# A change to a kernel

A Trainium2 kernel in Tile. Each change is traced through the code before it is run; then its result is given, and at the end why.

## The inputs

From the reference program:

~~~python
D_MODEL = 2048
BATCH = 1
SEQ = 1024
DEPTH = 1
DEC_BATCH = 8
DEC_SEQ = 8
PAST_LEN = 8192
PAGE_SIZE = 128
C_CONV = D_MODEL // 4
CONV_K = 31
DN_HEAD_DIM = 128
DN_HEADS = D_MODEL // 256
DN_WIDTH = DN_HEADS * DN_HEAD_DIM
DN_CONV_K = 4
DN_CHUNK = 64
MEM_HEADS = 4
MEM_HEAD_DIM = D_MODEL // 16
MEM_WIDTH = MEM_HEADS * MEM_HEAD_DIM
MEM_TOKENS = 256
MIX_WIDTH = C_CONV + DN_WIDTH + MEM_WIDTH
IN_SPLIT_SIZES = (C_CONV, C_CONV, C_CONV, 3 * DN_WIDTH, DN_WIDTH, DN_HEADS, DN_HEADS, MEM_WIDTH, MEM_WIDTH)
N_IN = 3 * C_CONV + 4 * DN_WIDTH + 2 * DN_HEADS + 2 * MEM_WIDTH
DEEPNORM_ALPHA = (2 * DEPTH) ** 0.25
DEEPNORM_BETA = (8 * DEPTH) ** -0.25
LN_EPS = 1e-5
NORM_EPS = 1e-6
kernel_name = "hymba_conformer_gdn_memory_step"
_first_inputs = setup_inputs
_narrow_inputs = setup_inputs
~~~

The reference program's inputs, by name, type and shape:

~~~text
x_prompt: float32 [1, 1024, 2048]
x_sample: float32 [8, 8, 2048]
mem_prompt: float32 [1, 256, 2048]
state_conv: float32 [1, 8, 30, 512]
state_qkv_conv: float32 [1, 8, 3, 3072]
state_delta: float32 [1, 8, 8, 128, 128]
cache_mem_k: float32 [1, 8, 256, 4, 128]
cache_mem_v: float32 [1, 8, 256, 4, 128]
w_in: float32 [1, 2048, 6672]
conv_w: float32 [1, 31, 512]
conv_b: float32 [1, 512]
conv_ln_g: float32 [1, 512]
conv_ln_b: float32 [1, 512]
qkv_conv_w: float32 [1, 4, 3072]
a_log: float32 [1, 8]
dt_bias: float32 [1, 8]
delta_norm_w: float32 [1, 128]
w_mem_k: float32 [1, 2048, 512]
w_mem_v: float32 [1, 2048, 512]
w_out: float32 [1, 2048, 2048]
ln_g: float32 [1, 2048]
ln_b: float32 [1, 2048]
~~~

## The kernel

This version passes the check below. Parts that the changes do not touch are left out, as marked.

~~~python
from collections import deque
from contextlib import ExitStack
import concourse.bass as bass
import concourse.tile as tile
from concourse import mybir
from concourse._compat import with_exitstack
F32 = mybir.dt.float32
F32R = mybir.dt.float32r
AF = mybir.ActivationFunctionType
ALU = mybir.AluOpType
AX = mybir.AxisListType
PSUM = bass.MemoryType.PSUM
DRAM = bass.MemoryType.DRAM
P = 128
KT = 16
NH = 8
DEPTH = 1
ALPHA = (2 * DEPTH) ** 0.25
LN_EPS = 1e-5
NORM_EPS = 1e-6
QSCALE = 128 ** -0.5
NTOK = (576, 512)
BANKS = (((0, 288), (288, 288)), ((0, 512),))
COL_GLU_A, COL_GLU_B, COL_CGATE = 0, 4, 8
COL_Q, COL_K, COL_V, COL_DGATE = 12, 20, 28, 36
COL_MQ, COL_MGATE = 44, 48
def ct_order():
    order = []
    for h in range(NH):
        order += [COL_K + h, COL_Q + h, COL_V + h, COL_DGATE + h]
    for j in range(4):
        order += [COL_GLU_A + j, COL_GLU_B + j]
    order += [COL_CGATE + j for j in range(4)]
    order += [COL_MQ + j for j in range(4)]
    order += [COL_MGATE + j for j in range(4)]
    return order
TRACK = dict(W=set(), T5=set(), Z=set(), U=set(), X=set())
class Model:
    def __init__(self):
        self.clk = dict(PE=0.0, ACT=0.0, DVE=0.0, POOL=0.0, SP=0.0, DMA=0.0)
        self.rt = {}
    @staticmethod
    def key(x):
        return getattr(x, "tensor", x).name
    def ready(self, tiles):
        return max([self.rt.get(self.key(t), 0.0) for t in tiles], default=0.0)
    def run(self, eng, cost, out, ins):
        t = max(self.clk[eng], self.ready(ins))
        end = t + cost
        self.clk[eng] = end
        for o in out:
            k = self.key(o)
            self.rt[k] = max(self.rt.get(k, 0.0), end + 150)
def _free(x):
    n = 1
    for d in x.shape[1:]:
        n *= d
    return n
class Proxy:
    def __init__(self, model, name, eng):
        self._m, self._n, self._e = model, name, eng
    def __getattr__(self, op):
        fn = getattr(self._e, op)
        m, name = self._m, self._n
        def call(**kw):
            r = fn(**kw)
            out = kw["out"]
            ins = [v for k, v in kw.items() if k != "out" and k != "accum_out" and hasattr(v, "shape")]
            outs = [out] + ([kw["accum_out"]] if "accum_out" in kw else [])
            n = _free(out)
            if op == "dma_start":
                m.clk["SP"] = t = max(m.clk["SP"] + 100, m.ready(ins))
                d = max(m.clk["DMA"], t) + n * out.shape[0] * 4 / 360.0
                m.clk["DMA"] = d
                for o in outs:
                    m.rt[m.key(o)] = d + 2200
                return r
            if name == "PE":
                if op == "transpose":
                    c = 109 if n > 64 else 56
                else:
                    c = n / 2.4 + 3 if kw["rhs"].dtype == F32R else max(n / 0.6, 110)
            elif name == "ACT":
                c = 100 + 0.83 * n + sum(93 for k in ("bias", "scale") if hasattr(kw.get(k), "shape"))
# ... lines 85 to 93 left out
class Side:
    def __init__(self, model):
        self.q = []
        self.m = model
    def add(self, g):
        self.q.append([g, ()])
    def tick(self, budget=1100, n=6, rounds=3):
        m = self.m
        done = 0
        t0 = m.clk["PE"]
        for rnd in range(rounds):
            for e in list(self.q):
                if done >= n or m.clk["PE"] - t0 >= budget:
                    return done
                if rnd and e[1] != "R":
                    continue
                if e[1] != "R" and m.ready(e[1]) > m.clk["PE"]:
                    continue
                try:
                    r = next(e[0])
                except StopIteration:
                    self.q.remove(e)
                    done += 1
                    continue
                if r == "B":
                    e[1] = ()
                    continue
                e[1] = r if isinstance(r, tuple) or r == "R" else ()
                if r != "R":
                    done += 1
        return done
    def drain(self, cond):
        idle = 0
        while cond():
            if self.tick() == 0:
                self.m.clk["PE"] += 200
                idle += 1
                if idle > 5000:
                    raise RuntimeError("side work stuck")
@with_exitstack
def hybrid_step(ctx, tc, I, O):
    nc = tc.nc
    md = Model()
    act, dve, pool, pe, sp = (
        Proxy(md, n, e)
        for n, e in (("ACT", nc.scalar), ("DVE", nc.vector), ("POOL", nc.gpsimd), ("PE", nc.tensor), ("SP", nc.sync))
    )
    xp = ctx.enter_context(tc.tile_pool(name="xp", bufs=1))
    rawp = ctx.enter_context(tc.tile_pool(name="rawp", bufs=5))
    wp = ctx.enter_context(tc.tile_pool(name="wp", bufs=4))
    psm = ctx.enter_context(tc.tile_pool(name="psm", bufs=3, space=PSUM))
    pss = ctx.enter_context(tc.tile_pool(name="pss", bufs=5, space=PSUM))
    drp = ctx.enter_context(tc.tile_pool(name="drp", bufs=1, space=DRAM))
    sctx = ExitStack()
    cst = sctx.enter_context(tc.tile_pool(name="cst", bufs=1))
    wk = sctx.enter_context(tc.tile_pool(name="wk", bufs=1))
    ctx.enter_context(tc.manual_schedule())
    NW, NX, NU, N5, NZ = 21, 2, 2, 13, 10
    uid = [0]
    def nm(s, cls=None):
        uid[0] += 1
        if cls:
            TRACK[cls].add(f"{s}{uid[0]}")
        return f"{s}{uid[0]}"
    def W(shape, dt=F32, name="w"):
        return wk.tile(shape, dt, tag="W", bufs=NW, name=nm(name, "W"))
    def T5(shape, dt=F32, name="t"):
        return wk.tile(shape, dt, tag="T5", bufs=N5, name=nm(name, "T5"))
    def Z(shape, name="z"):
        return wk.tile(shape, F32, tag="Z", bufs=NZ, name=nm(name, "Z"))
    live = [0]
    freed = [0.0] * 5
    def getps(name="ps"):
        while live[0] >= 5 or min(freed) > md.clk["PE"]:
            yield "B"
        freed.remove(min(freed))
        live[0] += 1
        return pss.tile([P, 512], F32, tag="s", name=nm(name))
    def relps(n=1):
        live[0] -= n
        freed.extend([max(md.clk["ACT"], md.clk["DVE"]) + 100] * n)
    side = Side(md)
    mixd = [[drp.tile([P, NTOK[p]], F32, name=f"mx{p}_{k}") for k in range(KT)] for p in range(2)]
    written = set()
    order = ct_order()
    def wsrc(ap):
        f = ap.rearrange("p k c -> p (k c)")
        return [("w", f[:, 0:1024], 1024), ("w", f[:, 1024:2048], 1024)]
    wcol = [wsrc(I["wt"][c]) for c in order]
    wmk, wmv = ([x for i in range(4) for x in wsrc(I[n][i])] for n in ("wmk", "wmv"))
    wo = [x for cb in range(4) for i in range(4) for x in wsrc(I["wo"][cb, i])]
    xa = [("xA", I["xa"][:, k, :], 576) for k in range(KT)]
    xb = [("xB", I["xb"][:, 2 * i:2 * i + 2, :].rearrange("p k t -> p (k t)"), 1024) for i in range(8)]
    ma = [("m0", (0, k, 1), 576) for k in range(KT)]
    mb = [("m1", (1, 2 * i, 2), 1024) for i in range(8)]
    seq = xa[:1] + wcol[0][:1] + xa[1:8] + wcol[0][1:] + xa[8:]
    for t in range(1, 52):
        if t == 44:
            for i in range(8):
                seq += [wmk[i], wmv[i]]
        seq += wcol[t]
    seq += xb[:4] + wcol[0][:1] + xb[4:6] + wcol[0][1:] + xb[6:]
    for t in range(1, 52):
        seq += wcol[t]
    seq += ma[:8] + wo[:1] + ma[8:12] + wo[1:2] + ma[12:] + wo[2:27]
    seq += mb[:2] + wo[27:29] + mb[2:4] + wo[29:31] + mb[4:6] + wo[31:] + wo[:1] + mb[6:] + wo[1:]
    loaded = deque()
    nload = [0]
    outst = [0]
    def load_more():
        while outst[0] < 5 and nload[0] < len(seq):
            kind, src, n = seq[nload[0]]
            t = rawp.tile([P, 1024], F32, tag="raw", name=nm("raw"))
            if kind[0] == "m":
                p, k0, nk = src
                w = NTOK[p]
                for i in range(nk):
                    assert (p, k0 + i) in written
                    sp.dma_start(out=t[:, i * w:(i + 1) * w], in_=mixd[p][k0 + i])
            else:
                sp.dma_start(out=t[:, :n], in_=src)
            loaded.append((kind, t))
            nload[0] += 1
            outst[0] += 1
    def take_x(kind):
        for i, (k, t) in enumerate(loaded):
            if k == kind:
                del loaded[i]
                return t
        raise RuntimeError("x not loaded")
    def done_raw():
        outst[0] -= 1
        load_more()
    ready = deque()
    cur = [None, 0]
    nsplit = [0]
    def split_quarter():
# ... lines 231 to 236 left out
        hi = wp.tile([P, 512], F32R, tag="wh", name=nm("wh"))
        lo = wp.tile([P, 512], F32R, tag="wl", name=nm("wl"))
        act.copy(out=hi, in_=s)
# ... lines 240 to 248 left out
    def ensure(n):
        while len(ready) < n:
            if not split_quarter():
                return
    def cvec(name, shape, src):
        t = cst.tile(shape, F32, name=name)
        sp.dma_start(out=t, in_=src)
        return t
    wbd = wk.tile([P, KT, 16], F32, tag="W", bufs=NW, name="wbd")
    sp.dma_start(out=wbd, in_=I["wbd"])
# ... lines 259 to 265 left out
    wbr = cst.tile([P, KT, 32], F32R, name="wbr")
    act.copy(out=wbr[:, :, 0:16], in_=wbd)
    dve.tensor_tensor(out=wbr[:, :, 16:32], in0=wbd, in1=wbr[:, :, 0:16].bitcast(F32), op=ALU.subtract)
    ident = cst.tile([P, P], F32, name="ident")
    ones = cst.tile([P, P], F32, name="ones")
    triu = cst.tile([P, P], F32, name="triu")
    tril = cst.tile([P, P], F32, name="tril")
    trilr = cst.tile([P, P], F32R, name="trilr")
    bl8r = cst.tile([64, 64], F32R, name="bl8r")
    bu8 = cst.tile([64, 64], F32, name="bu8")
    bl8 = cst.tile([64, 64], F32, name="bl8")
    blk8 = cst.tile([64, 64], F32, name="blk8")
    LV = (1, 2, 4)
    mlev = {s: cst.tile([64, 64], F32, name=f"mlev{s}") for s in LV}
    x0 = cst.tile([P, 4, 32], F32, name="x0")
    ubuf = [cst.tile([P, 4, P], F32, name=f"ubuf{i}") for i in range(3)]
    rbuf = [cst.tile([64, 4, 64], F32, name=f"rbuf{i}") for i in range(2)]
    powc = cst.tile([P, 8], F32, name="powc")
    nc.gpsimd.memset(ones, 1.0)
    nc.gpsimd.memset(powc[:, 0:4], -0.5)
    nc.gpsimd.memset(powc[:, 4:8], 0.5)
    def sel(out, in_, base, pattern, cm, fill=0.0):
        pool.affine_select(out=out, in_=in_, compare_op=ALU.is_ge, fill=fill, base=base, pattern=pattern,
                           channel_multiplier=cm)
# ... lines 290 to 293 left out
    def block(out, in_, s, n):
        o = out.rearrange("p (b t) -> p b t", t=s)
        i = in_.rearrange("p (b t) -> p b t", t=s)
        sel(o, i, 0, [[-s, n // s], [0, s]], 1)
        sel(o, o, s - 1, [[s, n // s], [0, s]], -1)
# ... lines 299 to 305 left out
    for s in LV:
        b2 = W([64, 64], name="b2")
        block(b2, ones[0:64, 0:64], 2 * s, 64)
        pool.tensor_tensor(out=mlev[s], in0=b2, in1=prev, op=ALU.subtract)
        pool.tensor_tensor(out=mlev[s], in0=mlev[s], in1=ups, op=ALU.mult)
        prev = b2
    for q in range(4):
        xq = W([P, 32, 16], name="xq")
        nc.gpsimd.memset(xq, 1.0)
        sel(xq, xq, -q, [[1, 32], [32, 16]], -4)
        sel(xq, xq, q, [[-1, 32], [-32, 16]], 4)
        dve.tensor_reduce(out=x0[:, q, :], in_=xq, axis=AX.X, op=ALU.add)
    for t in ubuf + rbuf:
        nc.gpsimd.memset(t, 0.0)
    nunit = [0]
    mbfree = [1]
    nea = cst.tile([P, NH], F32, name="nea")
    act.activation(out=nea, in_=alog, func=AF.Exp)
    pool.tensor_scalar(out=nea, in0=nea, scalar1=-1.0, scalar2=0.0, op0=ALU.mult, op1=ALU.add)
    qctx = cst.tile([P, 24, 3], F32, name="qctx")
    qpo = cst.tile([P, 24, 3], F32, name="qpo")
    uctx = cst.tile([P, 4, 30], F32, name="uctx")
    mkd = drp.tile([2, P, 512], F32, name="mkd")
    mem = {}
    Sst = [None] * NH
    def bc(m, n=4):
        return m.unsqueeze(1).to_broadcast([m.shape[0], n, m.shape[1]])
    def bl(z, n, w):
        return z.unsqueeze(2).to_broadcast([z.shape[0], n, w])
    gates = [None, None]
    def gen_gates(p, psl):
# ... lines 337 to 355 left out
        GT = cst.tile([P, 6, 40], F32, name=f"GT{p}")
        def G(i):
            return GT[:, i, :].rearrange("p (c h) -> p c h", h=NH)
# ... lines 359 to 361 left out
        x, nx, ex, t1, d, l1, r1, mx = (tmp[:, i] for i in range(8))
# ... lines 363 to 372 left out
        dve.reciprocal(out=r1, in_=d)
# ... lines 374 to 378 left out
        gh = cst.tile([P, 40], F32R, name=f"gh{p}")
        gl = cst.tile([P, 40], F32, name=f"gl{p}")
        gf = GT[:, 1, :]
        act.copy(out=gh, in_=gf)
# ... lines 383 to 397 left out
        if p == 0:
            egs = cst.tile([P, 8, 8], F32, name="egs")
# ... lines 400 to 408 left out
        gates[p] = dict(beta=beta, eg=eg, neg=neg, ed=ed, egl=egl, gh=gh.rearrange("p (c h) -> p c h", h=NH),
                        gl=gl.rearrange("p (c h) -> p c h", h=NH), egs=egs)
    def transposes(ps, src, n=4, rows=P, cols=P):
        for c in range(n):
            pe.transpose(out=ps[0:cols, c * rows:(c + 1) * rows], in_=src[:, c * cols:(c + 1) * cols],
                         identity=ident[0:rows, 0:rows])
    def g3(ps, n=4, w=P):
        return ps[:, 0:n * w].rearrange("p (c n) -> p c n", c=n)
    def put_mixed(p, k, m):
        yield (m,)
        sp.dma_start(out=mixd[p][k], in_=m)
        written.add((p, k))
    def evac_qkv(p, ci, psl):
        xr = wk.tile([P, 603], F32, tag="X", bufs=NX, name=nm("xr", "X"))
        xs = xr[:, 515:603].rearrange("p (b t) -> p b t", t=11)
        if p == 0:
            nc.gpsimd.memset(xr[:, 0:3], 0.0)
            act.copy(out=xr[:, 3:291], in_=psl[0][:, 0:288])
            act.copy(out=xr[:, 291:515], in_=psl[1][:, 0:224])
            act.copy(out=xs[:, :, 3:11], in_=psl[1][:, 224:288].rearrange("p (b t) -> p b t", t=8))
            pool.tensor_copy(out=xs[:, :, 0:3], in_=scx[:, ci, :].rearrange("p (b t) -> p b t", t=3))
            pool.tensor_copy(out=qctx[:, ci, :], in_=xr[:, 512:515])
            pool.tensor_copy(out=scx[:, ci, :].rearrange("p (b t) -> p b t", t=3), in_=xs[:, :, 8:11])
        else:
            pool.tensor_copy(out=xr[:, 0:3], in_=qctx[:, ci, :])
            act.copy(out=xr[:, 3:515], in_=psl[0])
            pool.tensor_copy(out=qpo[:, ci, :], in_=xr[:, 512:515])
        return xr, xs
    def gen_conv4(p, ci, xr, xs, u, key):
        acc = W([P, NTOK[p]], name="cv")
        dve.tensor_scalar(out=acc[:, 0:512], in0=xr[:, 0:512], scalar1=qcw[:, ci, 0:1], scalar2=None, op0=ALU.mult)
# ... lines 440 to 457 left out
    def gen_k(u):
# ... lines 459 to 485 left out
        D = W([P, 4, P], name="D")
# ... lines 487 to 490 left out
        dve.reciprocal(out=rk, in_=ss)
# ... lines 492 to 505 left out
        Y = W([P, 4, P], name="Y")
# ... lines 507 to 510 left out
        ysc = drp.tile([4, 4, 32, 32], F32, tag="ysc", bufs=3, name=nm("ysc"))
        xsc = drp.tile([4, 4, 32, 32], F32, tag="xsc", bufs=3, name=nm("xsc"))
# ... lines 513 to 519 left out
        mb = wk.tile([P, 32, 32], F32, tag="MB", bufs=1, name=nm("mb"))
        for g in range(8):
            sp.dma_start(out=mb[g:P:8], in_=ysc.rearrange("c b j i -> (c b) j i"))
        X = T5([P, 4, 32], name="X")
# ... lines 524 to 534 left out
        sp.dma_start(out=xsc.rearrange("c b (g q) i -> (c b g) (q i)", g=8), in_=X.rearrange("p q i -> p (q i)"))
        Uc = T5([P, 4, 32], name="Uc")
        sp.dma_start(out=Uc, in_=xsc.rearrange("c b j i -> (b j) c i"))
# ... lines 538 to 540 left out
        U = ubuf[n % 3]
        R = rbuf[n % 2]
# ... lines 543 to 578 left out
        act.copy(out=P6[64:128], in_=ps[64:128, 0:256].rearrange("p (c n) -> p c n", c=4))
# ... lines 580 to 586 left out
    def gen_q(u):
# ... lines 588 to 596 left out
        A = W([P, 4, P], name="A")
# ... lines 598 to 612 left out
    def gen_v(u):
        while "ok_v" not in u or "sg" not in u:
            yield "B"
        yield (u["vT"],)
        psV = yield from getps()
        transposes(psV, u["vT"])
        vs = W([P, 4, P], name="vs")
        for c in range(4):
            act.activation(out=vs[:, c, :], in_=psV[:, c * P:(c + 1) * P], func=AF.Identity, scale=u["sg"][:, c:c + 1])
        relps()
        u["vs"] = vs
        u["ok_V"] = True
    def gen_chain(u):
# ... lines 626 to 631 left out
        for c in range(4):
            cs = slice(c * P, (c + 1) * P)
            S = Sst[h]
# ... lines 635 to 657 left out
            Sn = wk.tile([P, P], F32, tag="S", bufs=NH + 2, name=nm("S"))
# ... lines 659 to 695 left out
    def gen_s(u):
# ... lines 697 to 723 left out
        dve.reciprocal(out=z[:, 1:2], in_=z[:, 0:1])
        B = z[:, 2:3]
# ... lines 726 to 737 left out
        D = T5([64, 64], name="Ds")
        act.activation(out=D, in_=ps[0:64, 0:64], func=AF.Exp)
        YA = T5([64, 2, 64], name="YAs")
        Y, A = YA[:, 0, :], YA[:, 1, :]
# ... lines 742 to 748 left out
        UR = T5([64, 2, 64], name="URs")
        U, R = UR[:, 0, :], UR[:, 1, :]
# ... lines 751 to 757 left out
        YP = T5([64, 2, 64], name="YPs")
# ... lines 759 to 826 left out
    def gen_cgroup(p, j, a_sb, psl):
        st = convst[p]
# ... lines 829 to 838 left out
        u = wk.tile([P, 846], F32, tag="U", bufs=NU, name=nm("u", "U"))
# ... lines 840 to 856 left out
        sp.dma_start(out=O["conv_s"][:, j, :] if p == 0 else O["conv_p"][:, j, :], in_=so)
# ... lines 858 to 861 left out
        for t in range(31):
# ... lines 863 to 865 left out
            if t == 0:
                dve.tensor_scalar(out=hc[:, 0:512], in0=u[:, 0:512], scalar1=w, scalar2=cvc[:, j, 31:32], op0=ALU.mult,
                                  op1=ALU.add)
                if p == 0:
                    dve.tensor_scalar(out=hs, in0=us[:, :, 0:8], scalar1=w, scalar2=cvc[:, j, 31:32], op0=ALU.mult,
                                      op1=ALU.add)
            else:
                dve.scalar_tensor_tensor(out=hc[:, 0:512], in0=u[:, t:t + 512], scalar=w, in1=hc[:, 0:512],
                                         op0=ALU.mult, op1=ALU.add)
                if p == 0:
                    dve.scalar_tensor_tensor(out=hs, in0=us[:, :, t:t + 8], scalar=w, in1=hs, op0=ALU.mult,
                                             op1=ALU.add)
            yield
        st["hc", j] = hc
        st["nconv"] = j + 1
    def lnmean(p, tiles):
        nt = NTOK[p]
        s = W([P, nt], name="lsum")
        pool.tensor_tensor(out=s, in0=tiles[0], in1=tiles[1], op=ALU.add)
        yield
        pool.tensor_tensor(out=s, in0=s, in1=tiles[2], op=ALU.add)
        yield
        pool.tensor_tensor(out=s, in0=s, in1=tiles[3], op=ALU.add)
        yield (s,)
        out = []
        for (o, n) in BANKS[p]:
            ps = yield from getps()
            pe.matmul(out=ps[:, 0:n], lhsT=ones, rhs=s[:, o:o + n], start=True, stop=True)
            out.append(ps)
        return out
    def gen_cln(p):
        st = convst[p]
# ... lines 898 to 916 left out
        rs = W([P, nt], name="rstd")
# ... lines 918 to 934 left out
    memst = [dict(), dict()]
    def softmax(sc, n, rows):
        z = Z([rows, 8], name="smz")
        mx, nm_, sm, rc = (z[:, 2 * i:2 * i + n] for i in range(4))
# ... lines 939 to 944 left out
        dve.reciprocal(out=rc, in_=sm)
# ... lines 946 to 948 left out
    def gen_att(p, h, mq):
        st = memst[p]
# ... lines 951 to 953 left out
        PT = [W([P, 4, P], name="PT") for _ in range(2)]
# ... lines 955 to 974 left out
        om = W([P, NTOK[p]], name="om")
# ... lines 976 to 980 left out
        act.copy(out=om[:, 0:512], in_=ps)
        relps()
        if p == 0:
# ... lines 984 to 1020 left out
            relps()
        st["natt"] = h + 1
        while ("g", h) not in st:
            yield "B"
        dve.tensor_tensor(out=om, in0=om, in1=st["g", h], op=ALU.mult)
        yield from put_mixed(p, 12 + h, om)
    xh, xl = [None] * KT, [None] * KT
    def split_x(k, src, n, first=False):
        xh[k] = xp.tile([P, n], F32R, tag=f"xh{k}", name=nm("xh"))
        xl[k] = xp.tile([P, n], F32R, tag=f"xl{k}", name=nm("xl"))
        act.copy(out=xh[k], in_=src)
        dve.tensor_tensor(out=xl[k], in0=src, in1=xh[k].bitcast(F32), op=ALU.subtract)
    def mm3(out, wh, wl, k, sl, first, last):
        pe.matmul(out=out, lhsT=wh, rhs=xh[k][:, sl], start=first, stop=False)
        pe.matmul(out=out, lhsT=wh, rhs=xl[k][:, sl], start=False, stop=False)
        pe.matmul(out=out, lhsT=wl, rhs=xh[k][:, sl], start=False, stop=last)
# ... lines 1037 to 1039 left out
    def finish(p, t, psl):
        c = order[t]
        nt = NTOK[p]
        def gate(c0, st_set):
            s = W([P, nt], name="sgate")
            for (o, n), ps in zip(BANKS[p], psl):
                act.activation(out=s[:, o:o + n], in_=ps[:, 0:n], func=AF.Silu)
            st_set(s)
        if COL_Q <= c < COL_DGATE:
            ci = c - COL_Q
            h = ci % 8
            key = "qkv"[ci // 8]
            if (p, h) not in units:
                side.drain(lambda: inflight[0] >= 3)
                inflight[0] += 1
                u = dict(p=p, h=h)
                units[p, h] = u
                if p == 0:
                    u["kqs"] = T5([P, 2, 64], name="kqs")
                    u["vs_T"] = T5([P, 64], name="vsT")
            u = units[p, h]
            xr, xs = evac_qkv(p, ci, psl)
            side.add(gen_conv4(p, ci, xr, xs, u, key))
            side.add({"k": gen_k, "q": gen_q, "v": gen_v}[key](u))
            if key == "v":
                if p == 0:
                    side.add(gen_s(u))
                side.add(gen_chain(u))
        elif COL_DGATE <= c < COL_MQ:
            u = units[p, c - COL_DGATE]
            gate(c, lambda s: u.__setitem__("sgate", s))
        elif c < COL_GLU_B:
            a = W([P, nt], name="a")
            for (o, n), ps in zip(BANKS[p], psl):
                act.copy(out=a[:, o:o + n], in_=ps[:, 0:n])
            hold["a", c] = a
        elif c < COL_CGATE:
            j = c - COL_GLU_B
            side.add(gen_cgroup(p, j, hold.pop(("a", j)), psl))
            if j == 3:
                side.add(gen_cln(p))
        elif c < COL_Q:
            gate(c, lambda s: convst[p].__setitem__(("g", c - COL_CGATE), s))
        elif c < COL_MGATE:
            mq = W([P, nt], name="mq")
            for (o, n), ps in zip(BANKS[p], psl):
                act.copy(out=mq[:, o:o + n], in_=ps[:, 0:n])
            side.add(gen_att(p, c - COL_MQ, mq))
        else:
            gate(c, lambda s: memst[p].__setitem__(("g", c - COL_MGATE), s))
    def gemm(p, t, prev_fin, xhook=None):
        psl = [None] * len(BANKS[p])
        for q in range(4):
            ensure(1)
            wh, wl = ready.popleft()
            ensure(2)
            for bi, (o, n) in enumerate(BANKS[p]):
                if psl[bi] is None:
                    psl[bi] = psm.tile([P, 512], F32, tag="m", name=nm("m"))
                for kk in range(4):
                    k = 4 * q + kk
                    cs = slice(kk * P, (kk + 1) * P)
                    mm3(psl[bi][:, 0:n], wh[:, cs], wl[:, cs], k, slice(o, o + n), k == 0, k == KT - 1)
                    if p == 1 and kk == 1:
                        side.tick()
                if q == 0 and bi == 0 and prev_fin is not None:
                    prev_fin()
                    prev_fin = None
                side.tick()
            if xhook:
                xhook(q)
            ensure(2)
        return lambda: finish(p, t, psl)
    psbd = [next_ps for next_ps in (pss.tile([P, 512], F32, tag="s", name=nm("bd")) for _ in range(2))]
    live[0] += 2
    del freed[:2]
    ps0 = [psm.tile([P, 512], F32, tag="m", name=nm("m")) for _ in range(2)]
    for k in range(KT):
# ... lines 1118 to 1122 left out
        cs = slice((k % 4) * P, (k % 4) * P + P)
        for bi, (o, n) in enumerate(BANKS[0]):
            for a, xx in enumerate((xh, xl)):
                pe.matmul(out=psbd[bi][0:32, 0:n], lhsT=wbr[:, k, :], rhs=xx[k][:, o:o + n],
                          start=(k == 0 and a == 0), stop=(k == KT - 1 and a == 1))
            mm3(ps0[bi][:, 0:n], w0h[:, cs], w0l[:, cs], k, slice(o, o + n), k == 0, k == KT - 1)
    side.add(gen_gates(0, psbd))
    fin = (lambda: finish(0, 0, ps0))
    ensure(2)
    def run_mem(prev_fin):
        prev_fin()
        side.drain(lambda: live[0] > 3)
        live[0] += 1
        freed.pop()
        bank = [psm.tile([P, 512], F32, tag="m", name=nm("mm")) for _ in range(3)]
        bank.append(pss.tile([P, 512], F32, tag="s", name=nm("mm")))
        mhl = deque()
        def load_mem(i):
            mr = W([P, 2, 256], name="mr")
            sp.dma_start(out=mr, in_=I["memT"][:, 2 * i:2 * i + 2, :])
            mh = W([P, 2, 256], F32R, name="mh")
            ml = W([P, 2, 256], F32R, name="ml")
            act.copy(out=mh, in_=mr)
            dve.tensor_tensor(out=ml, in0=mr, in1=mh.bitcast(F32), op=ALU.subtract)
            mhl.append((mh, ml))
        load_mem(0)
        for i in range(8):
            if i < 7:
                load_mem(i + 1)
            mh, ml = mhl.popleft()
            for wv in range(2):
                for kk in range(2):
                    ensure(1)
                    wh, wl = ready.popleft()
                    ensure(2)
                    k = 2 * i + kk
                    for mt in range(2):
                        sl = slice(mt * P, mt * P + P)
                        o = bank[2 * wv + mt]
                        pe.matmul(out=o, lhsT=mh[:, kk, sl], rhs=wh, start=(k == 0), stop=False)
                        pe.matmul(out=o, lhsT=mh[:, kk, sl], rhs=wl, start=False, stop=False)
                        pe.matmul(out=o, lhsT=ml[:, kk, sl], rhs=wh, start=False, stop=(k == KT - 1))
                    side.tick()
        mks = [W([P, 512], name="mks") for _ in range(2)]
        mvs = [W([P, 512], name="mvs") for _ in range(2)]
        for mt in range(2):
            act.copy(out=mks[mt], in_=bank[mt])
            act.copy(out=mvs[mt], in_=bank[2 + mt])
        relps()
        for mt in range(2):
            sp.dma_start(out=O["mem_k"][mt * P:(mt + 1) * P], in_=mks[mt])
            sp.dma_start(out=O["mem_v"][mt * P:(mt + 1) * P], in_=mvs[mt])
        def g():
            yield tuple(mks)
            mkT = [W([P, 2, 256], name="mkT") for _ in range(2)]
            for mt in range(2):
                ps = yield from getps()
                for h in range(4):
                    pe.transpose(out=ps[:, h * P:(h + 1) * P], in_=mks[mt][:, h * P:(h + 1) * P], identity=ident)
                for i in range(2):
                    act.copy(out=mkT[i][:, :, mt * P:(mt + 1) * P],
                             in_=ps[:, 256 * i:256 * i + 256].rearrange("p (c n) -> p c n", c=2))
                relps()
                yield
            mem["kT", 0], mem["v", 0] = mkT, mvs
            yield tuple(mkT)
            for i in range(2):
                sp.dma_start(out=mkd[i], in_=mkT[i].rearrange("p c n -> p (c n)"))
        side.add(g())
    def reload_mem():
        mkT = [W([P, 2, 256], name="mkT") for _ in range(2)]
        mvs = [W([P, 512], name="mvs") for _ in range(2)]
        for i in range(2):
            sp.dma_start(out=mkT[i].rearrange("p c n -> p (c n)"), in_=mkd[i])
            sp.dma_start(out=mvs[i], in_=O["mem_v"][i * P:(i + 1) * P])
        mem["kT", 1], mem["v", 1] = mkT, mvs
    def refill(kind, w, n):
        def hook(q):
            for i in range(4 // n):
                r = take_x(kind)
                for kk in range(n):
                    split_x(4 * q + n * i + kk, r[:, kk * w:(kk + 1) * w], w)
                done_raw()
        return hook
    for t in range(1, 52):
        if t == 44:
            run_mem(fin)
            fin = None
        fin = gemm(0, t, fin, refill("xB", 512, 2) if t == 51 else None)
    pb = pss.tile([P, 512], F32, tag="s", name=nm("bd"))
    live[0] += 1
    freed.pop()
    for k in range(KT):
        for a, xx in enumerate((xh, xl)):
            pe.matmul(out=pb[0:32, :], lhsT=wbr[:, k, :], rhs=xx[k], start=(k == 0 and a == 0),
                      stop=(k == KT - 1 and a == 1))
# ... lines 1219 to 1221 left out
        if k % 3 == 2:
            side.tick()
    side.add(gen_gates(1, [pb]))
    for t in range(52):
        if t == 44:
            reload_mem()
        fin = gemm(1, t, fin, refill("m0", 576, 1) if t == 51 else None)
        if t == 24:
            sp.dma_start(out=O["qkv_s"], in_=scx)
    fin()
    sp.dma_start(out=O["qkv_p"], in_=qpo)
    side.drain(lambda: side.q)
    sctx.close()
    yp = ctx.enter_context(tc.tile_pool(name="yp", bufs=1))
    lng = yp.tile([P, 2048], F32, name="lng")
    lnb = yp.tile([P, 2048], F32, name="lnb")
    epsc = yp.tile([P, 1], F32, name="epsc")
    nc.gpsimd.memset(epsc, LN_EPS)
    sp.dma_start(out=lng, in_=I["lng"].partition_broadcast(P))
    sp.dma_start(out=lnb, in_=I["lnb"].partition_broadcast(P))
    def final_ln(rows, y, bst, dst):
        mv = yp.tile([P, 2], F32, tag="mv", bufs=4, name=nm("mv"))
        dve.bn_aggr(out=mv[0:rows], in_=bst[0:rows])
        rs = yp.tile([P, 2], F32, tag="rs", bufs=4, name=nm("rs"))
        act.activation(out=rs[0:rows, 0:1], in_=mv[0:rows, 1:2], func=AF.Sqrt, bias=epsc[0:rows])
        dve.reciprocal(out=rs[0:rows, 0:1], in_=rs[0:rows, 0:1])
        dve.scalar_tensor_tensor(out=rs[0:rows, 1:2], in0=mv[0:rows, 0:1], scalar=-1.0, in1=rs[0:rows, 0:1],
                                 op0=ALU.mult, op1=ALU.mult)
        act.activation(out=y[0:rows], in_=y[0:rows], func=AF.Identity, scale=rs[0:rows, 0:1], bias=rs[0:rows, 1:2])
        dve.tensor_tensor(out=y[0:rows], in0=y[0:rows], in1=lng[0:rows], op=ALU.mult)
        pool.tensor_tensor(out=y[0:rows], in0=y[0:rows], in1=lnb[0:rows], op=ALU.add)
        sp.dma_start(out=dst, in_=y[0:rows])
    nxt = refill("m1", 512, 2)
    for g in range(2):
        tiles = [(i * P, P) for i in range(4)] + ([(512, 64)] if g == 0 else [])
        ys = [yp.tile([P, 2048], F32, tag="y", bufs=6, name=nm("y")) for _ in tiles]
        bst = [yp.tile([P, 4, 6], F32, tag="bst", bufs=10, name=nm("bst")) for _ in tiles]
        for cb in range(4):
            cs = slice(cb * 512, cb * 512 + 512)
            xt = []
            for (o, rows) in tiles:
                t = yp.tile([P, 512], F32, tag="xt", bufs=6, name=nm("xt"))
                src = I["xs"][:, cs] if rows == 64 else I["xp"][g * 512 + o:g * 512 + o + P, cs]
                sp.dma_start(out=t[0:rows], in_=src)
                xt.append(t)
            bank = []
            for i in range(len(tiles)):
                if i < 3:
                    bank.append(psm.tile([P, 512], F32, tag="m", name=nm("om")))
                else:
                    bank.append(pss.tile([P, 512], F32, tag="s", name=nm("om")))
            for k in range(KT):
                ensure(1)
                wh, wl = ready.popleft()
                ensure(2)
                for i, (o, rows) in enumerate(tiles):
                    b = bank[i][0:rows]
                    sl = slice(o, o + rows)
                    pe.matmul(out=b, lhsT=xh[k][:, sl], rhs=wh, start=(k == 0), stop=False)
                    pe.matmul(out=b, lhsT=xl[k][:, sl], rhs=wh, start=False, stop=False)
                    pe.matmul(out=b, lhsT=xh[k][:, sl], rhs=wl, start=False, stop=(k == KT - 1))
                if g == 0 and cb == 3 and k % 4 == 3:
                    nxt(k // 4)
            for i, (o, rows) in enumerate(tiles):
                dve.scalar_tensor_tensor(out=ys[i][0:rows, cs], in0=xt[i][0:rows], scalar=ALPHA, in1=bank[i][0:rows],
                                         op0=ALU.mult, op1=ALU.add)
            for i, (o, rows) in enumerate(tiles):
                dve.bn_stats(out=bst[i][0:rows, cb, :], in_=ys[i][0:rows, cs])
        for i, (o, rows) in enumerate(tiles):
            dst = O["y_s"] if rows == 64 else O["y_p"][g * 512 + o:g * 512 + o + P, :]
            final_ln(rows, ys[i], bst[i], dst)
_OUTS = {
    "y_p": (1024, 2048), "y_s": (64, 2048), "conv_p": (128, 4, 30), "qkv_p": (128, 24, 3), "delta_p": (8, 128, 128),
    "mem_k": (256, 512), "mem_v": (256, 512), "conv_s": (128, 4, 240), "qkv_s": (128, 24, 24),
    "delta_s": (8, 128, 8, 128),
# ... lines 1297 to 1300 left out
    xp, xs = a["x_prompt"][0], a["x_sample"].reshape(64, 2048)
    def chan(x):
        return x.T.reshape(16, 128, -1).transpose(1, 0, 2)
# ... lines 1304 to 1347 left out
def kernel(**inputs):
    import concourse.bacc as _bacc
    from concourse.bass_utils import run_bass_kernel_spmd as _run
    arrays = {f"in_{k}_dram": v for k, v in layout(inputs).items()}
    nc = _bacc.Bacc("TRN2", target_bir_lowering=False, num_devices=1)
    I = {k[3:-5]: nc.dram_tensor(k, v.shape, mybir.dt.from_np(v.dtype), kind="ExternalInput").ap()
         for k, v in arrays.items()}
    O = {k: nc.dram_tensor(f"out_{k}_dram", s, F32, kind="ExternalOutput").ap() for k, s in _OUTS.items()}
    with tile.TileContext(nc) as tc:
        hybrid_step(tc, I, O)
    r = _run(nc, [arrays], core_ids=[0])
    return unlayout({k: r.results[0][f"out_{k}_dram"] for k in _OUTS})
~~~

## The check

Each version is built for the chip and then run in the instruction-level simulator with its race detector on. The run must end, and the outputs must be finite and agree with the reference within bounds. A version can fail by a data race, a semaphore race, a deadlock, NaN or inf, wrong values, a read of memory that it has not written, or a refusal by the build. The simulator fills memory that was never written with NaN and refuses most reads of bytes that still belong to an earlier tile. Tile gives a tile its slot at its first write; tiles of one tag take their slots in the order in which the code first writes them, while other ready work may be reordered; a deadlock over slots is found when the kernel is built.

## Change 1, to the kernel above

~~~diff
--- before.py
+++ after.py
@@ -69,11 +69,11 @@
             outs = [out] + ([kw["accum_out"]] if "accum_out" in kw else [])
             n = _free(out)
             if op == "dma_start":
-                m.clk["SP"] = t = max(m.clk["SP"] + 100, m.ready(ins))
-                d = max(m.clk["DMA"], t) + n * out.shape[0] * 4 / 360.0
+                m.clk["SP"] = t = max(m.clk["SP"], m.ready(ins)) + (650 if out.shape[0] == 16 else 480)
+                d = max(m.clk["DMA"], t + 500) + n * out.shape[0] * 4 / 360.0
                 m.clk["DMA"] = d
                 for o in outs:
-                    m.rt[m.key(o)] = d + 2200
+                    m.rt[m.key(o)] = d + 1700
                 return r
             if name == "PE":
                 if op == "transpose":
@@ -148,7 +148,7 @@
     cst = sctx.enter_context(tc.tile_pool(name="cst", bufs=1))
     wk = sctx.enter_context(tc.tile_pool(name="wk", bufs=1))
     ctx.enter_context(tc.manual_schedule())
-    NW, NX, NU, N5, NZ = 21, 2, 2, 13, 10
+    NW, NX, NU, N5, NZ = 19, 2, 2, 13, 8
     uid = [0]
     def nm(s, cls=None):
         uid[0] += 1
@@ -173,7 +173,8 @@
         live[0] -= n
         freed.extend([max(md.clk["ACT"], md.clk["DVE"]) + 100] * n)
     side = Side(md)
-    mixd = [[drp.tile([P, NTOK[p]], F32, name=f"mx{p}_{k}") for k in range(KT)] for p in range(2)]
+    mixd = [drp.tile([KT, P, 512], F32, name=f"mx{p}") for p in range(2)]
+    mixs = drp.tile([P, KT, 64], F32, name="mxs")
     written = set()
     order = ct_order()
     def wsrc(ap):
@@ -184,8 +185,8 @@
     wo = [x for cb in range(4) for i in range(4) for x in wsrc(I["wo"][cb, i])]
     xa = [("xA", I["xa"][:, k, :], 576) for k in range(KT)]
     xb = [("xB", I["xb"][:, 2 * i:2 * i + 2, :].rearrange("p k t -> p (k t)"), 1024) for i in range(8)]
-    ma = [("m0", (0, k, 1), 576) for k in range(KT)]
-    mb = [("m1", (1, 2 * i, 2), 1024) for i in range(8)]
+    ma, mb = ([(f"m{p}", (p, 2 * i), 1024) for i in range(8)] for p in range(2))
+    ms = [("ms", None, 1024)]
     seq = xa[:1] + wcol[0][:1] + xa[1:8] + wcol[0][1:] + xa[8:]
     for t in range(1, 52):
         if t == 44:
@@ -195,8 +196,8 @@
     seq += xb[:4] + wcol[0][:1] + xb[4:6] + wcol[0][1:] + xb[6:]
     for t in range(1, 52):
         seq += wcol[t]
-    seq += ma[:8] + wo[:1] + ma[8:12] + wo[1:2] + ma[12:] + wo[2:27]
-    seq += mb[:2] + wo[27:29] + mb[2:4] + wo[29:31] + mb[4:6] + wo[31:] + wo[:1] + mb[6:] + wo[1:]
+    seq += ma[:4] + wo[:1] + ma[4:6] + wo[1:2] + ma[6:] + wo[2:3] + ms + wo[3:27]
+    seq += mb[:2] + wo[27:29] + mb[2:4] + wo[29:31] + mb[4:6] + wo[31:] + wo[:1] + mb[6:] + wo[1:] + wo[24:]
     loaded = deque()
     nload = [0]
     outst = [0]
@@ -204,12 +205,13 @@
         while outst[0] < 5 and nload[0] < len(seq):
             kind, src, n = seq[nload[0]]
             t = rawp.tile([P, 1024], F32, tag="raw", name=nm("raw"))
-            if kind[0] == "m":
-                p, k0, nk = src
-                w = NTOK[p]
-                for i in range(nk):
-                    assert (p, k0 + i) in written
-                    sp.dma_start(out=t[:, i * w:(i + 1) * w], in_=mixd[p][k0 + i])
+            if kind == "ms":
+                assert all((0, k) in written for k in range(KT))
+                sp.dma_start(out=t, in_=mixs.rearrange("p k t -> p (k t)"))
+            elif kind[0] == "m":
+                p, k0 = src
+                assert (p, k0) in written and (p, k0 + 1) in written
+                sp.dma_start(out=t.rearrange("p (k t) -> p k t", k=2), in_=mixd[p][k0:k0 + 2].rearrange("k p t -> p k t"))
             else:
                 sp.dma_start(out=t[:, :n], in_=src)
             loaded.append((kind, t))
@@ -309,12 +311,13 @@
         pool.tensor_tensor(out=mlev[s], in0=b2, in1=prev, op=ALU.subtract)
         pool.tensor_tensor(out=mlev[s], in0=mlev[s], in1=ups, op=ALU.mult)
         prev = b2
+    xqs = []
     for q in range(4):
         xq = W([P, 32, 16], name="xq")
         nc.gpsimd.memset(xq, 1.0)
         sel(xq, xq, -q, [[1, 32], [32, 16]], -4)
         sel(xq, xq, q, [[-1, 32], [-32, 16]], 4)
-        dve.tensor_reduce(out=x0[:, q, :], in_=xq, axis=AX.X, op=ALU.add)
+        xqs.append(xq)
     for t in ubuf + rbuf:
         nc.gpsimd.memset(t, 0.0)
     nunit = [0]
@@ -416,7 +419,9 @@
         return ps[:, 0:n * w].rearrange("p (c n) -> p c n", c=n)
     def put_mixed(p, k, m):
         yield (m,)
-        sp.dma_start(out=mixd[p][k], in_=m)
+        sp.dma_start(out=mixd[p][k], in_=m[:, 0:512])
+        if p == 0:
+            sp.dma_start(out=mixs[:, k, :], in_=m[:, 512:576])
         written.add((p, k))
     def evac_qkv(p, ci, psl):
         xr = wk.tile([P, 603], F32, tag="X", bufs=NX, name=nm("xr", "X"))
@@ -875,7 +880,7 @@
                 if p == 0:
                     dve.scalar_tensor_tensor(out=hs, in0=us[:, :, t:t + 8], scalar=w, in1=hs, op0=ALU.mult,
                                              op1=ALU.add)
-            yield
+            yield "R"
         st["hc", j] = hc
         st["nconv"] = j + 1
     def lnmean(p, tiles):
@@ -1024,9 +1029,10 @@
             yield "B"
         dve.tensor_tensor(out=om, in0=om, in1=st["g", h], op=ALU.mult)
         yield from put_mixed(p, 12 + h, om)
-    xh, xl = [None] * KT, [None] * KT
-    def split_x(k, src, n, first=False):
-        xh[k] = xp.tile([P, n], F32R, tag=f"xh{k}", name=nm("xh"))
+    xh, xl, xfull = [None] * KT, [None] * KT, [None] * KT
+    def split_x(k, src, n):
+        xfull[k] = xp.tile([P, 640], F32R, tag=f"xh{k}", name=nm("xh"))
+        xh[k] = xfull[k][:, 0:n]
         xl[k] = xp.tile([P, n], F32R, tag=f"xl{k}", name=nm("xl"))
         act.copy(out=xh[k], in_=src)
         dve.tensor_tensor(out=xl[k], in0=src, in1=xh[k].bitcast(F32), op=ALU.subtract)
@@ -1126,6 +1132,8 @@
                 pe.matmul(out=psbd[bi][0:32, 0:n], lhsT=wbr[:, k, :], rhs=xx[k][:, o:o + n],
                           start=(k == 0 and a == 0), stop=(k == KT - 1 and a == 1))
             mm3(ps0[bi][:, 0:n], w0h[:, cs], w0l[:, cs], k, slice(o, o + n), k == 0, k == KT - 1)
+    for q in range(4):
+        dve.tensor_reduce(out=x0[:, q, :], in_=xqs[q], axis=AX.X, op=ALU.add)
     side.add(gen_gates(0, psbd))
     fin = (lambda: finish(0, 0, ps0))
     ensure(2)
@@ -1196,19 +1204,19 @@
             sp.dma_start(out=mkT[i].rearrange("p c n -> p (c n)"), in_=mkd[i])
             sp.dma_start(out=mvs[i], in_=O["mem_v"][i * P:(i + 1) * P])
         mem["kT", 1], mem["v", 1] = mkT, mvs
-    def refill(kind, w, n):
+    def refill(kind):
         def hook(q):
-            for i in range(4 // n):
+            for k in range(4 * q, 4 * q + 4, 2):
                 r = take_x(kind)
-                for kk in range(n):
-                    split_x(4 * q + n * i + kk, r[:, kk * w:(kk + 1) * w], w)
+                for i in range(2):
+                    split_x(k + i, r[:, 512 * i:512 * i + 512], 512)
                 done_raw()
         return hook
     for t in range(1, 52):
         if t == 44:
             run_mem(fin)
             fin = None
-        fin = gemm(0, t, fin, refill("xB", 512, 2) if t == 51 else None)
+        fin = gemm(0, t, fin, refill("xB") if t == 51 else None)
     pb = pss.tile([P, 512], F32, tag="s", name=nm("bd"))
     live[0] += 1
     freed.pop()
@@ -1225,71 +1233,137 @@
     for t in range(52):
         if t == 44:
             reload_mem()
-        fin = gemm(1, t, fin, refill("m0", 576, 1) if t == 51 else None)
+        fin = gemm(1, t, fin, refill("m0") if t == 51 else None)
         if t == 24:
             sp.dma_start(out=O["qkv_s"], in_=scx)
     fin()
     sp.dma_start(out=O["qkv_p"], in_=qpo)
-    side.drain(lambda: side.q)
-    sctx.close()
-    yp = ctx.enter_context(tc.tile_pool(name="yp", bufs=1))
-    lng = yp.tile([P, 2048], F32, name="lng")
-    lnb = yp.tile([P, 2048], F32, name="lnb")
-    epsc = yp.tile([P, 1], F32, name="epsc")
-    nc.gpsimd.memset(epsc, LN_EPS)
-    sp.dma_start(out=lng, in_=I["lng"].partition_broadcast(P))
-    sp.dma_start(out=lnb, in_=I["lnb"].partition_broadcast(P))
-    def final_ln(rows, y, bst, dst):
-        mv = yp.tile([P, 2], F32, tag="mv", bufs=4, name=nm("mv"))
+    Y = {}
+    def open_out():
+        side.drain(lambda: side.q)
+        sctx.close()
+        yp = ctx.enter_context(tc.tile_pool(name="yp", bufs=1))
+        Y["p"] = yp
+        Y["g"], Y["b"] = (yp.tile([P, 2048], F32, name=n) for n in ("lng", "lnb"))
+        for k in "gb":
+            sp.dma_start(out=Y[k], in_=I["ln" + k].partition_broadcast(P))
+        Y["eps"] = yp.tile([P, 1], F32, name="epsc")
+        i0 = yp.tile([P, 64], F32, name="i0")
+        Y["id"] = yp.tile([P, 64], F32R, name="idr")
+        nc.gpsimd.memset(Y["eps"], LN_EPS)
+        nc.gpsimd.memset(i0, 1.0)
+        sel(i0, i0, -64, [[-1, 64]], 1)
+        sel(i0, i0, 64, [[1, 64]], -1)
+        pool.tensor_copy(out=Y["id"], in_=i0)
+    def load_xt(g, cb, i, o, rows):
+        cs = slice(cb * 512, cb * 512 + 512)
+        t = Y["p"].tile([P, 512], F32, tag="xt", bufs=6, name=nm("xt"))
+        sp.dma_start(out=t[0:rows], in_=I["xs"][:, cs] if rows == 64 else I["xp"][g * 512 + o:g * 512 + o + P, cs])
+        return t
+    def residual(rows, cb, y, bst, t, b):
+        ycb = y[0:rows, cb * 512:cb * 512 + 512]
+        dve.scalar_tensor_tensor(out=ycb, in0=t[0:rows], scalar=ALPHA, in1=b[0:rows], op0=ALU.mult, op1=ALU.add)
+        return bst[0:rows, cb, :], ycb
+    def gen_sample(cb, y, bst, t, b):
+        z = Y["p"].tile([P, 512], F32R, tag="zs", bufs=1, name=nm("zs"))
+        act.copy(out=z[64:128], in_=b[64:128])
+        yield (z,)
+        b2 = pss.tile([P, 512], F32, tag="s", name=nm("om"))
+        pe.matmul(out=b2[0:64], lhsT=Y["id"][64:128], rhs=z[64:128], start=True, stop=True)
+        yield (b2,)
+        o, i = residual(64, cb, y, bst, t, b)
+        dve.tensor_tensor(out=i, in0=i, in1=b2[0:64], op=ALU.add)
+        dve.bn_stats(out=o, in_=i)
+        if cb == 3:
+            yield
+            yield from gen_ln(64, y, bst, O["y_s"], False)
+    def gen_ln(rows, y, bst, dst, last):
+        mv = Y["p"].tile([P, 2], F32, tag="mv", bufs=6, name=nm("mv"))
+        rs = Y["p"].tile([P, 2], F32, tag="rs", bufs=6, name=nm("rs"))
+        r, nmr, mean = rs[0:rows, 0:1], rs[0:rows, 1:2], mv[0:rows, 0:1]
         dve.bn_aggr(out=mv[0:rows], in_=bst[0:rows])
-        rs = yp.tile([P, 2], F32, tag="rs", bufs=4, name=nm("rs"))
-        act.activation(out=rs[0:rows, 0:1], in_=mv[0:rows, 1:2], func=AF.Sqrt, bias=epsc[0:rows])
-        dve.reciprocal(out=rs[0:rows, 0:1], in_=rs[0:rows, 0:1])
-        dve.scalar_tensor_tensor(out=rs[0:rows, 1:2], in0=mv[0:rows, 0:1], scalar=-1.0, in1=rs[0:rows, 0:1],
-                                 op0=ALU.mult, op1=ALU.mult)
-        act.activation(out=y[0:rows], in_=y[0:rows], func=AF.Identity, scale=rs[0:rows, 0:1], bias=rs[0:rows, 1:2])
-        dve.tensor_tensor(out=y[0:rows], in0=y[0:rows], in1=lng[0:rows], op=ALU.mult)
-        pool.tensor_tensor(out=y[0:rows], in0=y[0:rows], in1=lnb[0:rows], op=ALU.add)
-        sp.dma_start(out=dst, in_=y[0:rows])
-    nxt = refill("m1", 512, 2)
+        act.activation(out=r, in_=mv[0:rows, 1:2], func=AF.Sqrt, bias=Y["eps"][0:rows])
+        dve.reciprocal(out=r, in_=r)
+        dve.scalar_tensor_tensor(out=nmr, in0=mean, scalar=-1.0, in1=r, op0=ALU.mult, op1=ALU.mult)
+        for cb in range(4):
+            cs = slice(512 * cb, 512 * cb + 512)
+            yc, gc, bb = y[0:rows, cs], Y["g"][0:rows, cs], Y["b"][0:rows, cs]
+            if not last:
+                yield (rs,)
+            act.activation(out=yc, in_=yc, func=AF.Identity, scale=r, bias=nmr)
+            if not last:
+                yield
+            dve.tensor_tensor(out=yc, in0=yc, in1=gc, op=ALU.mult)
+            (dve if last and cb != 1 else pool).tensor_tensor(out=yc, in0=yc, in1=bb, op=ALU.add)
+            if not last:
+                yield (y,)
+            sp.dma_start(out=dst[:, cs], in_=yc)
+    nxt = refill("m1")
+    r = take_x("ms")
+    xsh = []
+    for k in range(KT):
+        x2, sl = xfull[k], slice(64 * k, 64 * k + 64)
+        act.copy(out=x2[:, 512:576], in_=r[:, sl])
+        dve.tensor_tensor(out=x2[:, 576:640], in0=r[:, sl], in1=x2[:, 512:576].bitcast(F32), op=ALU.subtract)
+        xsh.append(x2[:, 512:640])
+    done_raw()
+    side.drain(lambda: live[0] > 2)
+    live[0] += 3
+    del freed[:3]
+    nblk = 0
     for g in range(2):
         tiles = [(i * P, P) for i in range(4)] + ([(512, 64)] if g == 0 else [])
-        ys = [yp.tile([P, 2048], F32, tag="y", bufs=6, name=nm("y")) for _ in tiles]
-        bst = [yp.tile([P, 4, 6], F32, tag="bst", bufs=10, name=nm("bst")) for _ in tiles]
-        for cb in range(4):
-            cs = slice(cb * 512, cb * 512 + 512)
-            xt = []
-            for (o, rows) in tiles:
-                t = yp.tile([P, 512], F32, tag="xt", bufs=6, name=nm("xt"))
-                src = I["xs"][:, cs] if rows == 64 else I["xp"][g * 512 + o:g * 512 + o + P, cs]
-                sp.dma_start(out=t[0:rows], in_=src)
-                xt.append(t)
-            bank = []
-            for i in range(len(tiles)):
-                if i < 3:
-                    bank.append(psm.tile([P, 512], F32, tag="m", name=nm("om")))
-                else:
-                    bank.append(pss.tile([P, 512], F32, tag="s", name=nm("om")))
+        ys, bst = [None] * 5, [None] * 5
+        phases = [(cb, range(len(tiles))) for cb in range(3 + (1 - g))]
+        if g:
+            phases += [(3, range(2)), (3, range(2, 4))]
+        for cb, idx in phases:
+            if nblk:
+                xt = {i: load_xt(g, cb, i, *tiles[i]) for i in idx}
+            bank = {}
+            for n, i in enumerate(idx):
+                tag = ("mmsss", "smmms")[nblk % 2][n]
+                bank[i] = (psm if tag == "m" else pss).tile([P, 512], F32, tag=tag, name=nm("om"))
             for k in range(KT):
                 ensure(1)
                 wh, wl = ready.popleft()
                 ensure(2)
-                for i, (o, rows) in enumerate(tiles):
-                    b = bank[i][0:rows]
+                for i in idx:
+                    b, (o, rows) = bank[i], tiles[i]
+                    if rows == 64:
+                        pe.matmul(out=b, lhsT=xsh[k], rhs=wh, start=(k == 0), stop=False)
+                        pe.matmul(out=b, lhsT=xsh[k], rhs=wl, start=False, stop=(k == KT - 1))
+                        continue
                     sl = slice(o, o + rows)
                     pe.matmul(out=b, lhsT=xh[k][:, sl], rhs=wh, start=(k == 0), stop=False)
                     pe.matmul(out=b, lhsT=xl[k][:, sl], rhs=wh, start=False, stop=False)
                     pe.matmul(out=b, lhsT=xh[k][:, sl], rhs=wl, start=False, stop=(k == KT - 1))
+                side.tick()
+                if nblk == 0 and k == 12:
+                    open_out()
+                    xt = {i: load_xt(g, cb, i, *tiles[i]) for i in idx}
                 if g == 0 and cb == 3 and k % 4 == 3:
                     nxt(k // 4)
-            for i, (o, rows) in enumerate(tiles):
-                dve.scalar_tensor_tensor(out=ys[i][0:rows, cs], in0=xt[i][0:rows], scalar=ALPHA, in1=bank[i][0:rows],
-                                         op0=ALU.mult, op1=ALU.add)
-            for i, (o, rows) in enumerate(tiles):
-                dve.bn_stats(out=bst[i][0:rows, cb, :], in_=ys[i][0:rows, cs])
-        for i, (o, rows) in enumerate(tiles):
-            dst = O["y_s"] if rows == 64 else O["y_p"][g * 512 + o:g * 512 + o + P, :]
-            final_ln(rows, ys[i], bst[i], dst)
+            last = g == 1 and cb == 3 and 3 in idx
+            st = []
+            for i in idx:
+                rows = tiles[i][1]
+                if cb == 0:
+                    ys[i] = Y["p"].tile([P, 2048], F32, tag="y", bufs=6, name=nm("y"))
+                    bst[i] = Y["p"].tile([P, 4, 6], F32, tag="bst", bufs=10, name=nm("bst"))
+                if rows == 64:
+                    side.add(gen_sample(cb, ys[i], bst[i], xt[i], bank[i]))
+                else:
+                    st.append(residual(rows, cb, ys[i], bst[i], xt[i], bank[i]))
+            for o, i in st:
+                dve.bn_stats(out=o, in_=i)
+            if cb == 3:
+                for i in idx:
+                    o, rows = tiles[i]
+                    if rows == P:
+                        side.add(gen_ln(P, ys[i], bst[i], O["y_p"][g * 512 + o:g * 512 + o + P, :], last))
+            nblk += 1
+    side.drain(lambda: side.q)
 _OUTS = {
     "y_p": (1024, 2048), "y_s": (64, 2048), "conv_p": (128, 4, 30), "qkv_p": (128, 24, 3), "delta_p": (8, 128, 128),
     "mem_k": (256, 512), "mem_v": (256, 512), "conv_s": (128, 4, 240), "qkv_s": (128, 24, 24),
~~~

### Trace

1. Hunks in order.
- Proxy: DMA cost numbers of the Python model change.
- Pools: NW 21 to 19, NZ 10 to 8.
- DRAM: `mixd` becomes two [16,128,512] tiles, plus `mixs` [128,16,64].
- `seq`: 8 paired `ma` items, one `ms`, an extra `wo[24:]`.
- `load_more`: paired and `ms` loads.
- Setup: the `x0` reduces move after the first GEMM.
- `put_mixed`: two stores for p == 0.
- `gen_cgroup`: `yield "R"`.
- `split_x`: `xh` tiles are 640 wide; `xfull` is new.
- `refill`: always 2 x 512.
- Output stage: `open_out` at k == 12 of block 0, sample rows packed as hi|lo, tags "m"/"s" alternate, layer norms as side work, g = 1 cb 3 split in two.

2. Mixed data. `mixd[p][k]` takes `m[:, 0:512]`, and `mixs[:, k, :]` takes `m[:, 512:576]` for p == 0. The load takes `mixd[p][k0:k0 + 2].rearrange("k p t -> p k t")` into [128,2,512], leaving partitions in dim 0 of the SBUF side. All 16 columns of `mixs` are written before its load, by `assert all((0, k) in written ...)`. These are DRAM tiles, so Tile orders each load behind its stores. Shapes and bytes agree.

3. Is `ms` loaded when `take_x("ms")` runs? Five raw tiles may be outstanding. The body of `split_quarter` is partly left out; a "w" raw of 1024 columns yields two quarters. Let a = A0..A7 and w = wo. Before p = 1, t = 51: r1 A0 A1 A2 A3.
- Hook 0 takes A0 A1, loading w0 A4; then r1 ends, loading A5.
- Hook 1 takes A2 A3, loading w1 A6.
- Hook 2 takes A4 A5, loading A7 w2.
- q = 3 finishes w0, loading ms. Hook 3 takes A6 A7, loading w3 w4.
The set is w1 w2 ms w3 w4, so `ms` is there.

4. Weight counts. Each block pops 16 pairs, or 8 raws. g = 0 has four blocks (32 raws). g = 1 has five (40 raws), matching 32 plus `wo[24:]`. Both cb 3 halves receive raws 24..31. The `mb` placement around wo[27] is unchanged and hooks still take two at k = 3, 7, 11, 15.

5. `xfull` life. Only the last p = 1 hook makes the m0 tiles; then columns 512:640 are written from `r`, hi then lo. `xsh[k]` is read through block 3 at step k. `nxt(k // 4)` replaces tiles 4q..4q+3 only after those matmuls are issued. No byte is read before its writer.

6. Sample arithmetic. With lhsT = [hi|lo], rows 0:64 of the bank are hi·wh + hi·wl and rows 64:128 are lo·(wh + wl). `act.copy(out=z[64:128], in_=b[64:128])` keeps partitions. `sel(i0, i0, -64, [[-1, 64]], 1)` keeps p - 64 - j >= 0, and the second keeps 64 + j - p >= 0: ones exactly at p = 64 + j. The matmul on partitions 64:128 therefore moves the low half to 0:64. Each VectorE op has one PSUM input, as the Trainium skill's PSUM page requires, and the matmul's K start of 64 is a legal row position.

7. PSUM slots. `side.drain(lambda: live[0] > 2)` leaves at most two side banks; block 0 takes three "s". Block 1 takes two "s" while the old sample bank and then `b2` remain: at most four. Block 2 takes three plus one, and `b2` is allocated after `act.copy` has read the old bank: five at most. "m" uses two or three, all read by `residual` before the next block, with no "m" bank left to side work there. The full bank is M = 128, so start clears all four quadrants.

8. `open_out` drains side work before `sctx.close()`. `ident`, `ones` and `ubuf` have no later reader. `xt` for block 0 loads right after. Generators after that point use only Y, `pss` and rows already held. `xt` needs five new plus one pending sample tile, exactly 6. `zs` with one buffer is read by the matmul a tick or so after its write, well before the next block.

9. Space. `xh` grows 16 x 64 x 4 = 4096 bytes; W shrinks 2 x 2304 = 4608. The first phase does not grow. Output phase: 77824 for x, 20480 raw, 16384 split, 16384 + 49152 + 12288 + about 4000 for yp, near 196500 bytes, under the roughly 208 KiB usable by about 16 KB.

10. NW = 19. The four `xq` tiles now stay live through the first GEMM, where no printed W write comes, and `x0` is reduced before any `gen_k`. In steady state the number of live W tiles depends on gen_k, gen_q, gen_chain and gen_cln, partly left out. Nothing printed shows more than 19.

11. "R" steps in `drain` return done = 0 and bump `idle`. Thirty-one taps over several groups are far below 5000.

12. `y` slots: is there a cycle? Five `y` tiles from g = 0 and four from g = 1 share 6 slots. At the end of block 4, `residual` for tiles 1..3 needs old tiles 0..2 to be finished, and those finish in `gen_ln` side steps. One `gen_ln` needs 1 + 4 x 3 = 13 steps; each tick gives each entry one step (n = 6, five entries), and block 4 has 16 ticks. The first `yield (rs,)` costs waiting: in the model DVE clears four residuals and four `bn_stats` about 5 us after the block, and ticks are 12 x 216 ns, or 2.6 us, apart. So the activations start near tick index 2. Old tile 0 then ends near index 13, and tiles 1 and 2 slip one or two ticks for the POOL add under `yield (y,)`, ending about index 14 and 15. The last tick is index 15.

13. The margin in step 12 is thin. The POOL cost is inside the left-out part of `call`, so a miss is not shown. Were old tile 2 late, its DVE and store steps would lie behind a slot wait, a deadlock. Printed numbers land inside the window.

14. Endings. For the last pair, `gen_ln(..., last)` yields nothing and runs whole in `side.drain(lambda: side.q)`. `rs` and `mv` have 6 buffers for at most five live tiles; `bst` has 10 for nine. All y, y_s slices are stored in four column pieces covering 2048.

15. Weighing. No certain fault was met. The riskiest new access is the g = 1 first write of `y` against g = 0 norms, closed by the 16 calls of `side.tick()` in block 4 against 13 steps each. The riskiest data read, `xsh`, is closed by `nxt(k // 4)` following its matmuls. The forecast is a pass, with a slot deadlock (y or W) as the chief alternative.

Verdict before the run: it passes the check (chance of passing: 70 in 100).

### Result

The version passed the check.

## Why change 1 passed

A near version read memory that it had not written, or went out of bounds:

~~~text
RuntimeError: Attempt to read data for sbuf tensor bst3291_18820 (id: 2655) accessed memory that's potentially conflicting with
  - mb2772_16105 (line 525, id: 2211)
~~~

From that version to this one:

~~~diff
--- before.py
+++ after.py
@@ -1275,4 +1275,7 @@
         dve.tensor_tensor(out=i, in0=i, in1=b2[0:64], op=ALU.add)
         dve.bn_stats(out=o, in_=i)
+        if cb == 3:
+            yield
+            yield from gen_ln(64, y, bst, O["y_s"], False)
     def gen_ln(rows, y, bst, dst, last):
         mv = Y["p"].tile([P, 2], F32, tag="mv", bufs=6, name=nm("mv"))
@@ -1358,6 +1361,6 @@
                 for i in idx:
                     o, rows = tiles[i]
-                    dst = O["y_s"] if rows == 64 else O["y_p"][g * 512 + o:g * 512 + o + P, :]
-                    side.add(gen_ln(rows, ys[i], bst[i], dst, last))
+                    if rows == P:
+                        side.add(gen_ln(P, ys[i], bst[i], O["y_p"][g * 512 + o:g * 512 + o + P, :], last))
             nblk += 1
     side.drain(lambda: side.q)
~~~

The easiest place to break is the sample rows' layer norm. `gen_sample` is side work. Its first call copies to `z`, its second issues the matmul into `b2`, and only its third runs `dve.bn_stats(out=o, in_=i)`, which fills `bst[0:64, 3, :]` for cb 3. `gen_ln` starts with `dve.bn_aggr(out=mv[0:rows], in_=bst[0:rows])` before any yield, and that reads all four columns.

In the near version `side.add(gen_ln(rows, ys[i], bst[i], dst, last))` queued the sample norm as a separate entry. It had no pending condition, so its first call could come while `gen_sample` was still at `yield (z,)`. `bn_aggr` was then written before the `bn_stats` for column 3. Dependencies follow the order in which the code writes accesses, so nothing made it wait. Those bytes had last belonged to `mb`, a `wk` tile freed by `sctx.close()`, and the message names that pair: `bst3291_18820` against `mb2772_16105`. This `bst` is the sample one: the full tiles' `bn_stats` are all written before their `gen_ln` is queued, and the differing lines move only the sample norm.

Here `yield from gen_ln(64, y, bst, O["y_s"], False)` follows `bn_stats` in the same generator, and `if rows == P:` keeps the sample out of the other queueing. The deciding rule, that a read needs an earlier-written writer, comes from the check and the code.

On a chip. No chip run of this version is shown, and a pass in the simulator leaves that open.

The trace in hindsight. The forecast was right, but no step closed the real risk. Step 14 counts `bst` slots only; the order of `bn_stats` and `bn_aggr` for the sample rows is never checked, and step 15 names `y` slots instead.

One count is false. Step 15's "13 steps each" holds for the `gen_ln` entries whose slots the g = 1 tiles need; the sample chain takes 3 + 13 = 16 calls, but its slot is not needed by them. Step 7, `"m" uses two or three`: block 7 has odd `nblk` and two tiles, so tags "sm" give one.

Steps 10 and 13 rest on left-out lines. The pass settles for this build that 19 W slots and 6 `y` slots suffice.

To carry over. When a pipeline tail becomes queued generators, check that the consumer's first call cannot be written before the producer's last store into the tile it reads, here every column of `bst`; a slot count does not show this.
